# A change to a kernel

A Trainium2 kernel in Tile. Each change is traced through the code before it is run; then its result is given, and at the end why.

## The inputs

From the reference program:

~~~python
D_MODEL = 1024
BATCH = 1
SEQ = 1024
DEPTH = 1
CHUNK = 64
Q_BLOCK = 128
HEAD_DIM = 64
N_HEADS_SB = 8
N_HEADS_FOX = 8
D_SB = N_HEADS_SB * HEAD_DIM
D_FOX = N_HEADS_FOX * HEAD_DIM
N_BRANCH = 2
IN_SIZES = (D_SB, D_SB, D_SB, D_SB,
            D_FOX, D_FOX, D_FOX, D_FOX,
            N_HEADS_FOX,
            N_BRANCH * D_MODEL)
D_IN = sum(IN_SIZES)
EPS = 1e-6
NEG_BIG = -1e30
kernel_name = "hybrid_stickbreaking_fox_gated_block"
_drawn_inputs = setup_inputs
def setup_inputs(seed: int = 0) -> dict:
    key = jax.random.key(seed)
    ks = jax.random.split(key, 12)
    f32 = jnp.float32
    d = D_MODEL
    x = jax.random.normal(ks[0], (BATCH, SEQ, d), f32)
    c = jax.random.normal(ks[1], (BATCH, d), f32)
    w_ada = jax.random.normal(ks[2], (DEPTH, d, 3 * d), f32) * (0.5 * d ** -0.5)
    b_ada = 0.02 * jax.random.normal(ks[3], (DEPTH, 3 * d), f32)
    norm_g = 1.0 + 0.02 * jax.random.normal(ks[4], (DEPTH, d), f32)
    w_in = jax.random.normal(ks[5], (DEPTH, d, D_IN), f32) * d ** -0.5
    b_forget = jax.random.uniform(ks[6], (DEPTH, N_HEADS_FOX), f32, 1.0, 4.0)
    w_o_sb = jax.random.normal(ks[7], (DEPTH, D_SB, d), f32) * D_SB ** -0.5
    w_o_fox = jax.random.normal(ks[8], (DEPTH, D_FOX, d), f32) * D_FOX ** -0.5
    b_gate = 0.02 * jax.random.normal(ks[9], (DEPTH, N_BRANCH * d), f32)
    w_out = jax.random.normal(ks[10], (DEPTH, d, d), f32) * d ** -0.5
    final_g = 1.0 + 0.02 * jax.random.normal(ks[11], (d,), f32)
    return {"x": x, "c": c, "w_ada": w_ada, "b_ada": b_ada, "norm_g": norm_g,
            "w_in": w_in, "b_forget": b_forget, "w_o_sb": w_o_sb, "w_o_fox": w_o_fox,
            "b_gate": b_gate, "w_out": w_out, "final_g": final_g}
def setup_inputs(seed=0):
    import zlib
    import numpy as np
    out = dict(_drawn_inputs(seed))
    spreads = {}
    factors = {'b_ada': 3.693, 'norm_g': 6.929, 'b_gate': 8.0, 'final_g': 2.826}
    for name, (base, spread) in spreads.items():
        noise = np.random.default_rng([zlib.crc32(name.encode()), seed]).standard_normal(out[name].shape)
        drawn = base * np.exp(spread * noise) if base else spread * noise
        out[name] = __import__('jax').numpy.asarray(drawn.astype(out[name].dtype))
    for name, factor in factors.items():
        out[name] = (out[name] * factor).astype(out[name].dtype)
    return out
~~~

## The kernel

This version passes the check below.

~~~python
from contextlib import ExitStack
import concourse.bass as bass
import concourse.tile as tile
from concourse import mybir
from concourse.masks import make_identity
from concourse._compat import with_exitstack
F32 = mybir.dt.float32
F32R = mybir.dt.float32r
AF = mybir.ActivationFunctionType
ALU = mybir.AluOpType
PSUM = bass.MemoryType.PSUM
DRAM = bass.MemoryType.DRAM
P = 128
S = 1024
D = 1024
HD = 64
KB = D // P
TB = S // P
NEG_BIG = -1e30
EPS = 1e-6
QA, KA, VA, ZA, QB, KBCOL, VB, ZB = (512 * i for i in range(8))
FCOL = 4096
GCOL = 4104
@with_exitstack
def tile_hybrid_block(ctx, tc, x, c, w_ada, b_ada, norm_g, w_in, b_forget,
                      w_o_sb, w_o_fox, b_gate, w_out, final_g, out):
    nc = tc.nc
    x2 = x[0]
    out2 = out[0]
    wada = w_ada[0]
    win = w_in[0].rearrange("(kb p) n -> p kb n", p=P)
    wout = w_out[0]
    const = ctx.enter_context(tc.tile_pool(name="const", bufs=1))
    ps_z = ctx.enter_context(tc.tile_pool(name="ps_z", bufs=2, space=PSUM))
    ps_acc = ctx.enter_context(tc.tile_pool(name="ps_acc", bufs=2, space=PSUM))
    ps_tp = ctx.enter_context(tc.tile_pool(name="ps_tp", bufs=1, space=PSUM))
    ps_pv = ctx.enter_context(tc.tile_pool(name="ps_pv", bufs=1, space=PSUM))
    dram = ctx.enter_context(tc.tile_pool(name="dram", bufs=1, space=DRAM))
    zd = [dram.tile([P, S], F32, name=f"zd{i}") for i in range(8)]
    gd = [dram.tile([P, S], F32, name=f"gd{i}") for i in range(16)]
    yd = [dram.tile([P, S], F32, name=f"yd{i}") for i in range(8)]
    fd = dram.tile([8, S], F32, name="fd")
    gated = dram.tile([1, D], F32, name="gated")
    nc.scalar.preload_act_table_set("natural_log_exp_and_others")
    ident = const.tile([P, P], F32, name="ident")
    make_identity(nc, ident)
    ones = const.tile([P, 1], F32, name="ones")
    nc.vector.memset(ones, 1.0)
    rows = const.tile([56, P], F32, name="rows")
    nc.sync.dma_start(rows[0:8, :], c[0].rearrange("(j p) -> j p", p=P))
    nc.sync.dma_start(rows[8:24, :], b_ada[0, 0:2048].rearrange("(j p) -> j p", p=P))
    nc.sync.dma_start(rows[24:32, :], norm_g[0].rearrange("(j p) -> j p", p=P))
    nc.sync.dma_start(rows[32:48, :], b_gate[0].rearrange("(j p) -> j p", p=P))
    bfg = const.tile([8, 1], F32, name="bfg")
    nc.sync.dma_start(bfg, b_forget[0].rearrange("(h o) -> h o", o=1))
    cols = const.tile([P, 48], F32, name="cols")
    pt = ps_tp.tile([P, 512], F32, name="tp", tag="tp")
    nc.tensor.transpose(pt[:, :48], rows[:48, :], ident[:48, :48])
    nc.vector.tensor_copy(cols, pt[:, :48])
    cT = cols[:, 0:8]
    b_shift, b_scale = cols[:, 8:16], cols[:, 16:24]
    gT = cols[:, 24:32]
    bg = cols[:, 32:48]
    amul = const.tile([P, KB], F32, name="amul")
    ashf = const.tile([P, KB], F32, name="ashf")
    hpool = ctx.enter_context(tc.tile_pool(name="hpool", bufs=16))
    wpool = ctx.enter_context(tc.tile_pool(name="wpool", bufs=2))
    def h_tile(dt, name):
        return hpool.tile([P, S], dt, name=name, tag="h")
    hhi = [h_tile(F32R, "hhi") for k in range(KB)]
    hlo = [h_tile(F32R, "hlo") for k in range(KB)]
    def load_raw(src, shape, name="wraw"):
        raw = wpool.tile(shape, F32, name=name, tag="wraw", bufs=3)
        nc.sync.dma_start(raw, src)
        return raw
    def split(hi, lo, raw, pool=False):
        nc.scalar.copy(hi, raw)
        (nc.gpsimd if pool else nc.vector).tensor_sub(lo, raw, hi)
        return hi, lo
    def load_w(src, shape, pool=False):
        raw = load_raw(src, shape)
        whi = wpool.tile(shape, F32R, name="whi", tag="whi")
        wlo = wpool.tile(shape, F32R, name="wlo", tag="wlo")
        return split(whi, wlo, raw, pool)
    def wcol(col0):
        return win[:, :, col0:col0 + P]
    WSH = [P, KB, P]
    def mm3(ps, w, x, first, last):
        nc.tensor.matmul(ps, w[0], x[0], start=first, stop=False)
        nc.tensor.matmul(ps, w[0], x[1], start=False, stop=False)
        nc.tensor.matmul(ps, w[1], x[0], start=False, stop=last)
    def proj_mm(ps, w, hf, k, first, last):
        t = slice(hf * 512, hf * 512 + 512)
        mm3(ps, (w[0][:, k, :], w[1][:, k, :]), (hhi[k][:, t], hlo[k][:, t]), first, last)
    def newton_rsqrt(pool, r, a, n=1):
        u = pool.tile([P, n], F32, name="nwt", tag="nwt", bufs=2)
        nc.vector.tensor_mul(u, r, r)
        nc.vector.tensor_mul(u, u, a)
        nc.vector.tensor_scalar(u, u, -0.5, 1.5, ALU.mult, ALU.add)
        nc.vector.tensor_mul(r, r, u)
    with tc.tile_pool(name="start", bufs=1) as sp:
        xt = []
        for t in range(TB):
            xx = sp.tile([P, D], F32, name=f"x{t}")
            nc.sync.dma_start(xx, x2[t * P:(t + 1) * P, :])
            xt.append(xx)
        adas = {}
        def load_ada(k):
            ada = sp.tile([P, KB, 2, P], F32, name="ada", tag="ada", bufs=4)
            for j in range(2):
                nc.sync.dma_start(
                    ada[:, :, j, :],
                    wada[:, j * D + k * P: j * D + (k + 1) * P].rearrange("(q p) n -> p q n", p=P))
            adas[k] = ada
        raws = []
        for k, col in enumerate((QA, KA, VA)):
            raws.append(load_raw(wcol(col), WSH))
            load_ada(k)
        xnT = sp.tile([P, KB, S], F32, name="xnT")
        for t0, t1 in ((0, 3), (3, 6), (6, 8)):
            n = t1 - t0
            ssum = sp.tile([P, n], F32, name="ssum", tag="ssum", bufs=2)
            for t in range(t0, t1):
                sq = sp.tile([P, D], mybir.dt.bfloat16, name="sq")
                nc.scalar.activation(sq, xt[t], AF.Square, accum_out=ssum[:, t - t0:t - t0 + 1])
            inv = sp.tile([P, n], F32, name="inv", tag="inv", bufs=2)
            nc.vector.tensor_scalar(ssum, ssum, 1.0 / D, EPS, ALU.mult, ALU.add)
            nc.scalar.activation(inv, ssum, AF.Ln)
            nc.scalar.activation(inv, inv, AF.Exp, scale=-0.5)
            newton_rsqrt(sp, inv, ssum, n)
            for t in range(t0, t1):
                nc.vector.tensor_scalar(xt[t], xt[t], inv[:, t - t0:t - t0 + 1], None, ALU.mult)
                pt = ps_z.tile([P, S], F32, name="z", tag="z")
                for k in range(KB):
                    nc.tensor.transpose(pt[:, k * P:(k + 1) * P], xt[t][:, k * P:(k + 1) * P], ident)
                for b, copy in ((0, nc.vector.tensor_copy), (1, nc.scalar.copy)):
                    copy(xnT[:, 4 * b:4 * b + 4, t * P:(t + 1) * P],
                         pt[:, b * 512:(b + 1) * 512].rearrange("p (a b) -> p a b", a=4))
        first_w = []
        for i, raw in enumerate(raws):
            pool, nm = (wpool, ("whi", "wlo")) if i < 2 else (sp, ("vhi", "vlo"))
            first_w.append(split(pool.tile(WSH, F32R, name=nm[0]), pool.tile(WSH, F32R, name=nm[1]), raw, True))
        def modulate(k):
            if k not in adas:
                load_ada(k)
            ada = adas[k]
            am = sp.tile([P, 2, 2, P], F32, name="am", tag="am", bufs=2)
            for q in range(KB):
                o = am[:, q % 2]
                if q < 2:
                    nc.vector.tensor_scalar(o, ada[:, q], cT[:, q:q + 1], None, ALU.mult)
                else:
                    nc.vector.scalar_tensor_tensor(o, ada[:, q], cT[:, q:q + 1], o, ALU.mult, ALU.add)
            pm = ps_pv.tile([P, 512], F32, name="pv", tag="pv")
            for j in range(2):
                for i in range(2):
                    nc.tensor.matmul(pm[:, j:j + 1], am[:, i, j, :], ones, start=i == 0, stop=i == 1)
            nc.vector.tensor_add(ashf[:, k:k + 1], pm[:, 0:1], b_shift[:, k:k + 1])
            nc.vector.tensor_add(amul[:, k:k + 1], pm[:, 1:2], b_scale[:, k:k + 1])
            nc.vector.scalar_tensor_tensor(amul[:, k:k + 1], amul[:, k:k + 1], 1.0, gT[:, k:k + 1],
                                           ALU.add, ALU.mult)
            h32 = xnT[:, k, :]
            nc.scalar.activation(h32, h32, AF.Identity, bias=ashf[:, k:k + 1], scale=amul[:, k:k + 1])
            split(hhi[k], hlo[k], h32, pool=True)
        za = [ps_z.tile([P, S], F32, name="z", tag="z") for _ in range(2)]
        accs = [[z[:, 0:512], z[:, 512:1024]] for z in za]
        accs.append([ps_acc.tile([P, 512], F32, name="acc", tag="acc") for _ in range(2)])
        for k in range(2):
            modulate(k)
        for k in range(KB):
            if k + 2 < KB:
                modulate(k + 2)
            for w, a in zip(first_w, accs):
                for hf in range(2):
                    proj_mm(a[hf], w, hf, k, k == 0, k == KB - 1)
    class Filler:
        def __init__(self):
            self.units, self.debt = [], 0.0
        def add(self, units):
            self.units += units
        def run(self, steps):
            self.debt += steps
            while self.units and self.debt >= 0.5:
                if next(self.units[0], None) is None:
                    self.units.pop(0)
                else:
                    self.debt -= 1.0
            if not self.units:
                self.debt = 0.0
    filler = Filler()
    at = ctx.enter_context(tc.tile_pool(name="attn", bufs=1, reuse_waits="tile"))
    qs, ks, kx, vv, fb = {}, {}, {}, {}, {}
    def split_rows(dst, src, r, t, scale):
        own, oth = slice(r, r + HD), slice(HD - r, P - r)
        if scale == 1.0:
            nc.scalar.copy(dst[own, t], src[own, :])
            nc.vector.tensor_sub(dst[oth, t], src[own, :], dst[own, t])
        else:
            nc.scalar.activation(dst[own, t], src[own, :], AF.Copy, scale=scale)
            nc.vector.scalar_tensor_tensor(dst[oth, t], src[own, :], scale, dst[own, t],
                                           ALU.mult, ALU.subtract)
    def evac_q(p, hf, ps):
        t = slice(hf * 512, hf * 512 + 512)
        for j in range(2):
            if hf == 0:
                qs[p, j] = at.tile([P, S], F32R, name="qs", tag="qs", bufs=3)
            split_rows(qs[p, j], ps, j * HD, t, HD ** -0.5)
    def evac_k(p, hf, ps):
        t = slice(hf * 512, hf * 512 + 512)
        for j in range(2):
            if hf == 0:
                ks[p, j] = at.tile([P, S], F32R, name="ks", tag="ks", bufs=3)
                kx[p, j] = at.tile([P, S], F32R, name="kx", tag="kx", bufs=3)
            split_rows(ks[p, j], ps, j * HD, t, 1.0)
            nc.gpsimd.dma_start(kx[p, j][0:HD, t], ks[p, j][HD:P, t])
            nc.gpsimd.dma_start(kx[p, j][HD:P, t], ks[p, j][0:HD, t])
    def evac_v(p, hf, ps):
        if hf == 0:
            vv[p] = at.tile([P, TB, 2, P], F32R, name="vv", tag="vv", bufs=2)
        vt = at.tile([P, 512], F32, name="vt", tag="vt", bufs=1)
        nc.scalar.copy(vt, ps)
        pt = ps_tp.tile([P, 512], F32, name="tp", tag="tp")
        for j in range(4):
            nc.tensor.transpose(pt[:, j * P:(j + 1) * P], vt[:, j * P:(j + 1) * P], ident)
        src = pt.rearrange("p (a b d) -> p a b d", a=4, b=2)
        dst = vv[p][:, hf * 4:hf * 4 + 4]
        split(dst[:, :, :, 0:HD], dst[:, :, :, HD:P], src)
    stg = [None]
    def sigmoid(o, z):
        nc.scalar.activation(o, z, AF.Abs)
        nc.scalar.activation(o, o, AF.Exp, scale=-1.0)
        nc.scalar.activation(o, o, AF.Ln, bias=1.0)
        nc.vector.scalar_tensor_tensor(o, z, 0.0, o, ALU.min, ALU.subtract)
        nc.scalar.activation(o, o, AF.Exp)
    def evac_z(p, hf, ps):
        t = slice(hf * 512, hf * 512 + 512)
        if hf == 0:
            stg[0] = at.tile([P, S], F32, name="stg", tag="stg", bufs=1)
        o = stg[0][:, t]
        nc.vector.tensor_copy(o, ps)
        tmp = at.tile([P, 512], F32, name="sgt", tag="vt", bufs=1)
        sigmoid(tmp, o)
        nc.gpsimd.tensor_mul(o, o, tmp)
        if hf == 1:
            nc.sync.dma_start(zd[p], stg[0])
    def evac_g(j, hf, ps):
        t = slice(hf * 512, hf * 512 + 512)
        if hf == 0:
            stg[0] = at.tile([P, S], F32, name="stg", tag="stg", bufs=1)
        o = stg[0][:, t]
        if j < 8:
            tmp = at.tile([P, 512], F32, name="sgt", tag="vt", bufs=1)
            nc.vector.tensor_scalar(tmp, ps, bg[:, j:j + 1], None, ALU.add)
            sigmoid(o, tmp)
        else:
            nc.vector.tensor_scalar(o, ps, bg[:, j:j + 1], None, ALU.add)
        if hf == 1:
            nc.sync.dma_start(gd[j], stg[0])
    def acc_tile():
        return ps_acc.tile([P, 512], F32, name="acc", tag="acc")
    def proj(col0, evac, arg):
        box = []
        def unit(hf):
            if hf == 0:
                box.append(load_w(wcol(col0), WSH))
            ps = acc_tile()
            for k in range(KB):
                proj_mm(ps, box[0], hf, k, k == 0, k == KB - 1)
                yield 1
            evac(arg, hf, ps)
        return [unit(0), unit(1)]
    def qcol(p):
        return (QA if p < 4 else QB) + (p % 4) * P
    def proj_qk(p):
        return proj(qcol(p), evac_q, p) + proj(qcol(p) + 512, evac_k, p)
    def proj_v(p):
        return proj(qcol(p) + 1024, evac_v, p)
    def proj_z(p):
        return proj(qcol(p) + 1536, evac_z, p)
    def proj_g(j):
        return proj(GCOL + j * P, evac_g, j)
    def forget_gates():
        fraw = at.tile([P, KB, 8], F32, name="fraw")
        nc.sync.dma_start(fraw, win[:, :, FCOL:FCOL + 8])
        wf = at.tile([P, KB, 40], F32R, name="wf", tag="pw", bufs=6)
        nc.vector.memset(wf.bitcast(F32), 0.0)
        split(wf[:, :, 0:8], wf[:, :, 32:40], fraw)
        fl = at.tile([8, S], F32, name="fl", tag="fb", bufs=2)
        for hf in range(2):
            t = slice(hf * 512, hf * 512 + 512)
            ps = acc_tile()
            for k in range(KB):
                nc.tensor.matmul(ps[:40], wf[:, k, :], hhi[k][:, t], start=k == 0, stop=False)
                nc.tensor.matmul(ps[:40], wf[:, k, :], hlo[k][:, t], start=False, stop=k == KB - 1)
            f0 = at.tile([8, 512], F32, name="f0", tag="vt", bufs=1)
            nc.scalar.activation(f0, ps[32:40, :], AF.Identity, bias=bfg)
            nc.vector.tensor_add(fl[:, t], ps[0:8, :], f0)
        fa = at.tile([8, S], F32, name="fa", tag="fb", bufs=2)
        nc.scalar.activation(fa, fl, AF.Abs)
        nc.scalar.activation(fa, fa, AF.Exp, scale=-1.0)
        nc.scalar.activation(fa, fa, AF.Ln, bias=1.0)
        nc.vector.scalar_tensor_tensor(fa, fl, 0.0, fa, ALU.min, ALU.subtract)
        nc.vector.tensor_tensor_scan(fl, fa, fa, 0.0, ALU.add, ALU.bypass)
        nc.vector.tensor_scalar(fl, fl, -1.0, None, ALU.mult)
        nc.sync.dma_start(fd, fl)
    def residual_gate():
        acc = at.tile([P, D], F32, name="gacc", tag="fb", bufs=2)
        for k in range(KB):
            ar = load_raw(wada[k * P:(k + 1) * P, 2 * D:3 * D], [P, D])
            if k == 0:
                nc.vector.tensor_scalar(acc, ar, cT[:, 0:1], None, ALU.mult)
            else:
                nc.vector.scalar_tensor_tensor(acc, ar, cT[:, k:k + 1], acc, ALU.mult, ALU.add)
        row = at.tile([1, D], F32, name="grow", tag="fb", bufs=2)
        nc.sync.dma_start(row, b_ada[0:1, 2 * D:3 * D])
        for hf in range(2):
            t = slice(hf * 512, hf * 512 + 512)
            ps = acc_tile()
            nc.tensor.matmul(ps[:1], ones, acc[:, t], start=True, stop=True)
            nc.vector.tensor_add(row[:, t], ps[:1], row[:, t])
        nc.sync.dma_start(gated, row)
    def scores(p, j, i):
        n = (i + 1) * P
        nq = max(n, 256)
        z = ps_z.tile([P, S], F32, name="z", tag="z")
        nch = 1 if nq <= 512 else 2
        w = nq // nch
        tq = slice(i * P, (i + 1) * P)
        for ch in range(nch):
            s = slice(ch * w, ch * w + w)
            o = z[:, ch * 512:ch * 512 + w]
            nc.tensor.matmul(o, qs[p, j][:, tq], ks[p, j][:, s], start=True, stop=False)
            nc.tensor.matmul(o, qs[p, j][:, tq], kx[p, j][:, s], start=False, stop=True)
        if nch == 1:
            return z[:, :n], (lambda tl: tl[:, :n])
        return (z.rearrange("p (a b) -> p a b", a=2)[:, :, :w],
                lambda tl: tl[:, :n].rearrange("p (a b) -> p a b", a=2))
    def block_sb(p, j, i):
        n = (i + 1) * P
        dg = slice(i * P, n)
        z, v3 = scores(p, j, i)
        L = at.tile([P, S], F32, name="pw", tag="pw", bufs=6)
        nc.scalar.activation(v3(L), z, AF.Abs)
        nc.scalar.activation(L[:, :n], L[:, :n], AF.Exp, scale=-1.0)
        nc.scalar.activation(L[:, :n], L[:, :n], AF.Ln, bias=1.0)
        nc.vector.scalar_tensor_tensor(v3(L), z, 0.0, v3(L), ALU.max, ALU.add)
        nc.gpsimd.affine_select(L[:, dg], L[:, dg], [[-1, P]], ALU.is_gt, 0.0, base=0, channel_multiplier=1)
        nc.vector.tensor_tensor_scan(L[:, :n][:, ::-1],
                                     L[:, :n][:, ::-1], L[:, :n][:, ::-1], 0.0, ALU.add, ALU.bypass)
        nc.gpsimd.affine_select(L[:, dg], L[:, dg], [[-1, P]], ALU.is_gt, -NEG_BIG, base=0, channel_multiplier=1)
        nc.vector.tensor_tensor(v3(L), z, v3(L), ALU.subtract)
        nc.scalar.activation(L[:, :n], L[:, :n], AF.Exp)
        return L
    last_exp = [None]
    def block_fox(p, j, i):
        n = (i + 1) * P
        dg = slice(i * P, n)
        z, v3 = scores(p, j, i)
        F = fb[p, j]
        nc.gpsimd.affine_select(F[:, dg], F[:, dg], [[-1, P]], ALU.is_ge, NEG_BIG, base=0, channel_multiplier=1)
        L = at.tile([P, S], F32, name="pw", tag="pw", bufs=6)
        mx = at.tile([P, 1], F32, name="mx", tag="mx", bufs=4)
        nc.vector.tensor_tensor_reduce(v3(L), z, v3(F), 1.0, -3.0e38, ALU.add, ALU.max, mx)
        nc.vector.tensor_scalar(mx, mx, -1.0, None, ALU.mult)
        sm = at.tile([P, 1], F32, name="sm", tag="sm", bufs=4)
        last_exp[0] = nc.scalar.activation(L[:, :n], L[:, :n], AF.Exp, bias=mx, accum_out=sm)
        nc.vector.reciprocal(sm, sm)
        nc.vector.tensor_scalar(L[:, :n], L[:, :n], sm, None, ALU.mult)
        return L
    def pv(p, j, m, w0, w1, steps):
        rows_ = slice(j * HD, (j + 1) * HD)
        tcol = slice(m * 256, (m + 1) * 256)
        y2 = ps_pv.tile([P, 512], F32, name="pv", tag="pv")[:, :256]
        for g in range(m + 1):
            pt = ps_tp.tile([P, 512], F32, name="tp", tag="tp")
            hl = at.tile([P, 2, 512], F32R, name="pt", tag="pt", bufs=4)
            hi, lo = hl[:, 0, :], hl[:, 1, :]
            s0 = 2 * g * P
            if g < m:
                for b in range(2):
                    for a, w in enumerate((w0, w1)):
                        nc.tensor.transpose(pt[:, (2 * b + a) * P:(2 * b + a + 1) * P],
                                            w[:, s0 + b * P:s0 + (b + 1) * P], ident)
                live = slice(0, 512)
                off = (0, 256)
            else:
                nc.gpsimd.memset(hl[:, :, 0:P].bitcast(F32), 0.0)
                nc.tensor.transpose(pt[:, P:2 * P], w1[:, s0 + P:s0 + 2 * P], ident)
                nc.tensor.transpose(pt[:, 2 * P:3 * P], w0[:, s0:s0 + P], ident)
                nc.tensor.transpose(pt[:, 3 * P:4 * P], w1[:, s0:s0 + P], ident)
                live = slice(P, 512)
                off = (256, 0)
            split(hi[:, live], lo[:, live], pt[:, live])
            filler.run(steps)
            for b in range(2):
                v = vv[p][:, 2 * g + b, j, :]
                r = slice(off[b], off[b] + 256)
                nc.tensor.matmul(y2, v, hi[:, r], start=g == 0 and b == 0, stop=False)
                nc.tensor.matmul(y2, v, lo[:, r], start=False, stop=g == m and b == 1)
        tmp = at.tile([HD, 256], F32, name="y2t", tag="y2t", bufs=2)
        nc.scalar.copy(tmp, y2[HD:P, :])
        yt = at.tile([P, 256], F32, name="yT", tag="yT", bufs=2)[rows_, :]
        nc.vector.tensor_add(yt, y2[0:HD, :], tmp)
        if p < 7:
            nc.sync.dma_start(yd[p][rows_, tcol], yt)
        else:
            nc.vector.tensor_mul(yt, yt, zs7[0][rows_, tcol])
            split(yg[7][0][rows_, tcol], yg[7][1][rows_, tcol], yt)
    def attention(p, j, steps, between=None):
        block = block_sb if p < 4 else block_fox
        if p >= 4:
            h = (p - 4) * 2 + j
            fb[p, j] = at.tile([P, S], F32, name="fb", tag="fb", bufs=2)
            nc.sync.dma_start(fb[p, j], fd[h:h + 1, :].to_broadcast((P, S)))
        prev = None
        for m in range(3, -1, -1):
            w1 = block(p, j, 2 * m + 1)
            w0 = block(p, j, 2 * m)
            if prev is not None:
                pv(*prev, steps / 10.0)
            prev = (p, j, m, w0, w1)
            if m == 3:
                filler.run(steps / 10.0)
        pv(*prev, steps / 10.0)
    yg, zs7, mA, merged, g1 = {}, [None], [], [], {}
    def gate_branch(p, hi, lo):
        yr = load_raw(yd[p], [P, S])
        zr = load_raw(zd[p], [P, S])
        nc.vector.tensor_mul(yr, yr, zr)
        yg[p] = split(hi, lo, yr)
    def gate_a():
        for p in range(4):
            gate_branch(p, h_tile(F32R, "yah"), h_tile(F32R, "yal"))
        for n in range(8):
            g = h_tile(F32, "mA")
            nc.sync.dma_start(g, gd[n])
            mA.append(g)
    def gate_b4():
        zs7[0] = at.tile([P, S], F32, name="zs7", tag="qs", bufs=3)
        nc.sync.dma_start(zs7[0], zd[7])
        yg[7] = (at.tile([P, S], F32R, name="y7h", tag="ks", bufs=3),
                 at.tile([P, S], F32R, name="y7l", tag="kx", bufs=3))
        t = at.tile([P, 2, S], F32R, name="y4", tag="vv", bufs=2)
        gate_branch(4, t[:, 0, :], t[:, 1, :])
    def gate_b(p):
        gate_branch(p, at.tile([P, S], F32R, name="ybh", tag="ks", bufs=3),
                    at.tile([P, S], F32R, name="ybl", tag="kx", bufs=3))
    wo = [w_o_sb[0].rearrange("(kb p) n -> p kb n", p=P), w_o_fox[0].rearrange("(kb p) n -> p kb n", p=P)]
    def out_mm(ps, w, n, br, t):
        for k in range(4):
            y = yg[br * 4 + k]
            c0 = slice((n % 2) * P, (n % 2) * P + P)
            mm3(ps, (w[0][:, k, c0], w[1][:, k, c0]), (y[0][:, t], y[1][:, t]), k == 0, k == 3)
            yield 1
    def out_a():
        box = []
        def unit(n, hf):
            if hf == 0 and n % 2 == 0:
                box.append(load_w(wo[0][:, :, n * P:(n + 2) * P], [P, 4, 2 * P]))
            t = slice(hf * 512, hf * 512 + 512)
            ps = acc_tile()
            yield from out_mm(ps, box[-1], n, 0, t)
            nc.vector.tensor_mul(mA[n][:, t], ps, mA[n][:, t])
        return [unit(n, hf) for n in range(8) for hf in range(2)]
    MTAGS = [("pw", 6)] * 6 + [("pt", 4)] * 4 + [("qs", 3)] * 3 + [("fb", 2)] * 2 + [("stg", 1)]
    wsp = []
    def load_wout():
        k = len(wsp)
        raw = load_raw(wout[k * P:(k + 1) * P, :], [P, D])
        wsp.append(split(h_tile(F32R, "woh"), h_tile(F32R, "wol"), raw))
    def out_b():
        for n in range(8):
            if n % 2 == 0:
                w = load_w(wo[1][:, :, n * P:(n + 2) * P], [P, 4, 2 * P])
            g = load_raw(gd[8 + n], [P, S])
            with tc.issue_after(last_exp[0].ins):
                nc.scalar.activation(g, g, AF.Sigmoid)
            hl = []
            for i in range(2):
                tag, nb = MTAGS[2 * n + i]
                hl.append(at.tile([P, S], F32R, name="mrg", tag=tag, bufs=nb))
            ps = ps_z.tile([P, S], F32, name="z", tag="z")
            for hf in range(2):
                t = slice(hf * 512, hf * 512 + 512)
                for _ in out_mm(ps[:, t], w, n, 1, t):
                    pass
                nc.vector.tensor_mul(g[:, t], ps[:, t], g[:, t])
                nc.gpsimd.tensor_add(mA[n][:, t], mA[n][:, t], g[:, t])
                split(hl[0][:, t], hl[1][:, t], mA[n][:, t])
            merged.append(hl)
            for _ in range((1, 1, 1, 1, 1, 0, 1, 2)[n]):
                load_wout()
    for hf in range(2):
        evac_q(0, hf, accs[0][hf])
        evac_k(0, hf, accs[1][hf])
        evac_v(0, hf, accs[2][hf])
    zg = [u for p in range(4) for u in proj_z(p)]
    zg += [u for j in range(8, 16) for u in proj_g(j)]
    zg += [u for p in range(4, 8) for u in proj_z(p)]
    zg += [u for j in range(8) for u in proj_g(j)]
    share = [(4, 2), (3, 2), (2, 1), (2, 1), (2, 1), (2, 1), (1, 0)]
    assert sum(a + b for a, b in share) == 24
    def once(fn, *a):
        fn(*a)
        return
        yield
    for p in range(7):
        n0, n1 = share[p]
        filler.add(proj_v(p + 1) + zg[:2 * n0])
        if p == 2:
            filler.add([once(forget_gates)])
        if p == 3:
            filler.add([once(residual_gate)])
        attention(p, 0, 16 * (1 + n0))
        filler.run(1000)
        filler.add(proj_qk(p + 1) + zg[2 * n0:2 * (n0 + n1)])
        zg = zg[2 * (n0 + n1):]
        attention(p, 1, 16 * (2 + n1))
        filler.run(1000)
    gate_a()
    gate_b4()
    filler.add(out_a())
    attention(7, 0, 26)
    filler.add([once(gate_b, 5)])
    attention(7, 1, 26)
    gate_b(6)
    filler.run(1000)
    out_b()
    gf = at.tile([P, 2, D], F32, name="gf", tag="vv", bufs=2)
    gate, fg = gf[:, 0, :], gf[:, 1, :]
    nc.sync.dma_start(gate, gated.to_broadcast((P, D)))
    nc.sync.dma_start(fg, final_g.rearrange("(o n) -> o n", o=1).to_broadcast((P, D)))
    for t in range(TB):
        tt = slice(t * P, (t + 1) * P)
        xr = load_raw(x2[tt, :], [P, D])
        ps = ps_z.tile([P, D], F32, name="z", tag="z")
        for hf in range(2):
            n = slice(hf * 512, hf * 512 + 512)
            for k in range(KB):
                mm3(ps[:, n], (merged[k][0][:, tt], merged[k][1][:, tt]), (wsp[k][0][:, n], wsp[k][1][:, n]),
                    k == 0, k == KB - 1)
        r = wpool.tile([P, D], F32, name="r", tag="whi")
        nc.vector.tensor_mul(r, ps, gate)
        nc.vector.tensor_add(r, r, xr)
        ssum = at.tile([P, 1], F32, name="ssum", tag="mx", bufs=4)
        nc.scalar.activation(xr, r, AF.Square, accum_out=ssum)
        inv = at.tile([P, 1], F32, name="inv", tag="sm", bufs=4)
        nc.vector.tensor_scalar(ssum, ssum, 1.0 / D, EPS, ALU.mult, ALU.add)
        nc.scalar.activation(inv, ssum, AF.Sqrt)
        nc.vector.reciprocal(inv, inv)
        newton_rsqrt(at, inv, ssum)
        nc.vector.scalar_tensor_tensor(r, r, inv, fg, ALU.mult, ALU.mult)
        nc.sync.dma_start(out2[tt, :], r)
_INS = ['x', 'c', 'w_ada', 'b_ada', 'norm_g', 'w_in', 'b_forget', 'w_o_sb', 'w_o_fox', 'b_gate', 'w_out', 'final_g']
_OUTS = [((1, 1024, 1024), 'float32')]
def kernel(**inputs):
    import numpy as _np
    import concourse.bacc as _bacc
    import concourse.tile as _tile
    from concourse import mybir as _mybir
    from concourse.bass_utils import run_bass_kernel_spmd as _run
    nc = _bacc.Bacc("TRN2", target_bir_lowering=False, num_devices=1)
    arrays, args = {}, []
    for name in _INS:
        a = _np.ascontiguousarray(inputs[name])
        arrays[f"in_{name}_dram"] = a
        args.append(nc.dram_tensor(f"in_{name}_dram", a.shape, _mybir.dt.from_np(a.dtype), kind="ExternalInput").ap())
    for i, (shape, dtype) in enumerate(_OUTS):
        dt = _mybir.dt.from_np(_np.dtype(dtype))
        args.append(nc.dram_tensor(f"out_{i}_dram", shape, dt, kind="ExternalOutput").ap())
    with _tile.TileContext(nc) as tc:
        tile_hybrid_block(tc, *args)
    r = _run(nc, [arrays], core_ids=[0])
    got = tuple(r.results[0][f"out_{i}_dram"] for i in range(len(_OUTS)))
    return got[0]
~~~

## The check

Each version is built for the chip and then run in the instruction-level simulator with its race detector on. The run must end, and the outputs must be finite and agree with the reference within bounds. A version can fail by a data race, a semaphore race, a deadlock, NaN or inf, wrong values, a read of memory that it has not written, or a refusal by the build. The simulator fills memory that was never written with NaN and refuses most reads of bytes that still belong to an earlier tile. Tile gives a tile its slot at its first write; tiles of one tag take their slots in the order in which the code first writes them, while other ready work may be reordered; a deadlock over slots is found when the kernel is built. The race detector takes semaphore waits and drains, with what follows from them, as order. Queue order serves between TensorE's matmuls and transposes, except in the row-tile case below; on another engine it does not order a compute instruction's write after an earlier compute instruction's read, whatever the distance. It also counts as data races, when nothing orders them, two engines on one PSUM bank and 32-partition quadrant, reads included; two matmuls from different row tiles of one tiling mode into one bank and quadrant; and two Pool instructions in which different Q7 cores both read or both write the same 16 partitions, the cores being counted from each operand's start partition. A wait on an engine's compute instruction covers its earlier compute instructions. Most reads of SBUF or PSUM bytes last written under another tensor's name are refused, padding included.

## Change 1, to the kernel above

~~~diff
--- before.py
+++ after.py
@@ -36,7 +36,6 @@
     ps_tp = ctx.enter_context(tc.tile_pool(name="ps_tp", bufs=1, space=PSUM))
     ps_pv = ctx.enter_context(tc.tile_pool(name="ps_pv", bufs=1, space=PSUM))
     dram = ctx.enter_context(tc.tile_pool(name="dram", bufs=1, space=DRAM))
-    zd = [dram.tile([P, S], F32, name=f"zd{i}") for i in range(8)]
     gd = [dram.tile([P, S], F32, name=f"gd{i}") for i in range(16)]
     yd = [dram.tile([P, S], F32, name=f"yd{i}") for i in range(8)]
     fd = dram.tile([8, S], F32, name="fd")
@@ -173,20 +172,36 @@
             for w, a in zip(first_w, accs):
                 for hf in range(2):
                     proj_mm(a[hf], w, hf, k, k == 0, k == KB - 1)
+    class Unit:
+        def __init__(self, gen, load=None):
+            self.gen, self.load = gen, load
+        def preload(self):
+            if self.load is not None:
+                self.load()
+                self.load = None
     class Filler:
         def __init__(self):
-            self.units, self.debt = [], 0.0
-        def add(self, units):
-            self.units += units
+            self.units, self.debt, self.last = [], 0.0, None
         def run(self, steps):
             self.debt += steps
-            while self.units and self.debt >= 0.5:
-                if next(self.units[0], None) is None:
+            while self.units and self.debt >= 0.5 and self.last is not False:
+                u = self.units[0]
+                u.preload()
+                for v in self.units[1:3]:
+                    if v.load is not None:
+                        v.preload()
+                        break
+                if next(u.gen, None) is None:
                     self.units.pop(0)
+                    if u is self.last:
+                        self.last = False
                 else:
                     self.debt -= 1.0
-            if not self.units:
+        def finish(self, unit):
+            if unit in self.units:
                 self.debt = 0.0
+            while unit in self.units:
+                self.run(1.0)
     filler = Filler()
     at = ctx.enter_context(tc.tile_pool(name="attn", bufs=1, reuse_waits="tile"))
     qs, ks, kx, vv, fb = {}, {}, {}, {}, {}
@@ -232,17 +247,16 @@
         nc.scalar.activation(o, o, AF.Ln, bias=1.0)
         nc.vector.scalar_tensor_tensor(o, z, 0.0, o, ALU.min, ALU.subtract)
         nc.scalar.activation(o, o, AF.Exp)
+    zs, zunit = {}, {}
     def evac_z(p, hf, ps):
         t = slice(hf * 512, hf * 512 + 512)
         if hf == 0:
-            stg[0] = at.tile([P, S], F32, name="stg", tag="stg", bufs=1)
-        o = stg[0][:, t]
+            zs[p] = at.tile([P, S], F32, name="zs", tag="zs" if p < 7 else "stg", bufs=1)
+        o = zs[p][:, t]
         nc.vector.tensor_copy(o, ps)
         tmp = at.tile([P, 512], F32, name="sgt", tag="vt", bufs=1)
         sigmoid(tmp, o)
         nc.gpsimd.tensor_mul(o, o, tmp)
-        if hf == 1:
-            nc.sync.dma_start(zd[p], stg[0])
     def evac_g(j, hf, ps):
         t = slice(hf * 512, hf * 512 + 512)
         if hf == 0:
@@ -261,14 +275,12 @@
     def proj(col0, evac, arg):
         box = []
         def unit(hf):
-            if hf == 0:
-                box.append(load_w(wcol(col0), WSH))
             ps = acc_tile()
             for k in range(KB):
                 proj_mm(ps, box[0], hf, k, k == 0, k == KB - 1)
                 yield 1
             evac(arg, hf, ps)
-        return [unit(0), unit(1)]
+        return [Unit(unit(0), lambda: box.append(load_w(wcol(col0), WSH))), Unit(unit(1))]
     def qcol(p):
         return (QA if p < 4 else QB) + (p % 4) * P
     def proj_qk(p):
@@ -280,7 +292,7 @@
     def proj_g(j):
         return proj(GCOL + j * P, evac_g, j)
     def forget_gates():
-        fraw = at.tile([P, KB, 8], F32, name="fraw")
+        fraw = at.tile([P, KB, 8], F32, name="fraw", tag="y2t", bufs=2)
         nc.sync.dma_start(fraw, win[:, :, FCOL:FCOL + 8])
         wf = at.tile([P, KB, 40], F32R, name="wf", tag="pw", bufs=6)
         nc.vector.memset(wf.bitcast(F32), 0.0)
@@ -397,14 +409,15 @@
                 r = slice(off[b], off[b] + 256)
                 nc.tensor.matmul(y2, v, hi[:, r], start=g == 0 and b == 0, stop=False)
                 nc.tensor.matmul(y2, v, lo[:, r], start=False, stop=g == m and b == 1)
+        filler.finish(zunit[p])
         tmp = at.tile([HD, 256], F32, name="y2t", tag="y2t", bufs=2)
         nc.scalar.copy(tmp, y2[HD:P, :])
         yt = at.tile([P, 256], F32, name="yT", tag="yT", bufs=2)[rows_, :]
         nc.vector.tensor_add(yt, y2[0:HD, :], tmp)
+        nc.gpsimd.tensor_mul(yt, yt, zs[p][rows_, tcol])
         if p < 7:
             nc.sync.dma_start(yd[p][rows_, tcol], yt)
         else:
-            nc.vector.tensor_mul(yt, yt, zs7[0][rows_, tcol])
             split(yg[7][0][rows_, tcol], yg[7][1][rows_, tcol], yt)
     def attention(p, j, steps, between=None):
         block = block_sb if p < 4 else block_fox
@@ -422,12 +435,9 @@
             if m == 3:
                 filler.run(steps / 10.0)
         pv(*prev, steps / 10.0)
-    yg, zs7, mA, merged, g1 = {}, [None], [], [], {}
+    yg, mA, merged = {}, [], []
     def gate_branch(p, hi, lo):
-        yr = load_raw(yd[p], [P, S])
-        zr = load_raw(zd[p], [P, S])
-        nc.vector.tensor_mul(yr, yr, zr)
-        yg[p] = split(hi, lo, yr)
+        yg[p] = split(hi, lo, load_raw(yd[p], [P, S]), p % 2 == 1)
     def gate_a():
         for p in range(4):
             gate_branch(p, h_tile(F32R, "yah"), h_tile(F32R, "yal"))
@@ -436,8 +446,6 @@
             nc.sync.dma_start(g, gd[n])
             mA.append(g)
     def gate_b4():
-        zs7[0] = at.tile([P, S], F32, name="zs7", tag="qs", bufs=3)
-        nc.sync.dma_start(zs7[0], zd[7])
         yg[7] = (at.tile([P, S], F32R, name="y7h", tag="ks", bufs=3),
                  at.tile([P, S], F32R, name="y7l", tag="kx", bufs=3))
         t = at.tile([P, 2, S], F32R, name="y4", tag="vv", bufs=2)
@@ -452,26 +460,31 @@
             c0 = slice((n % 2) * P, (n % 2) * P + P)
             mm3(ps, (w[0][:, k, c0], w[1][:, k, c0]), (y[0][:, t], y[1][:, t]), k == 0, k == 3)
             yield 1
+    def wo_load(br, n):
+        return load_w(wo[br][:, :, n * P:(n + 2) * P], [P, 4, 2 * P])
     def out_a():
         box = []
         def unit(n, hf):
-            if hf == 0 and n % 2 == 0:
-                box.append(load_w(wo[0][:, :, n * P:(n + 2) * P], [P, 4, 2 * P]))
             t = slice(hf * 512, hf * 512 + 512)
             ps = acc_tile()
-            yield from out_mm(ps, box[-1], n, 0, t)
+            yield from out_mm(ps, box[n // 2], n, 0, t)
             nc.vector.tensor_mul(mA[n][:, t], ps, mA[n][:, t])
-        return [unit(n, hf) for n in range(8) for hf in range(2)]
+        def load(n):
+            return lambda: box.append(wo_load(0, n))
+        return [Unit(unit(n, hf), load(n) if hf == 0 and n % 2 == 0 else None) for n in range(8) for hf in range(2)]
     MTAGS = [("pw", 6)] * 6 + [("pt", 4)] * 4 + [("qs", 3)] * 3 + [("fb", 2)] * 2 + [("stg", 1)]
     wsp = []
     def load_wout():
         k = len(wsp)
         raw = load_raw(wout[k * P:(k + 1) * P, :], [P, D])
         wsp.append(split(h_tile(F32R, "woh"), h_tile(F32R, "wol"), raw))
+    wnext = [None]
     def out_b():
         for n in range(8):
             if n % 2 == 0:
-                w = load_w(wo[1][:, :, n * P:(n + 2) * P], [P, 4, 2 * P])
+                w = wnext[0]
+                if n < 6:
+                    wnext[0] = wo_load(1, n + 2)
             g = load_raw(gd[8 + n], [P, S])
             with tc.issue_after(last_exp[0].ins):
                 nc.scalar.activation(g, g, AF.Sigmoid)
@@ -494,36 +507,50 @@
         evac_q(0, hf, accs[0][hf])
         evac_k(0, hf, accs[1][hf])
         evac_v(0, hf, accs[2][hf])
-    zg = [u for p in range(4) for u in proj_z(p)]
-    zg += [u for j in range(8, 16) for u in proj_g(j)]
-    zg += [u for p in range(4, 8) for u in proj_z(p)]
-    zg += [u for j in range(8) for u in proj_g(j)]
-    share = [(4, 2), (3, 2), (2, 1), (2, 1), (2, 1), (2, 1), (1, 0)]
-    assert sum(a + b for a, b in share) == 24
     def once(fn, *a):
-        fn(*a)
-        return
-        yield
+        def gen():
+            fn(*a)
+            return
+            yield
+        return Unit(gen())
+    gs = [proj_g(j) for j in list(range(8, 16)) + list(range(8))]
+    shares = [(2, 1), (2, 1), (2, 1), (2, 1), (1, 1), (0, 1), (0, 1)]
+    plan = {}
     for p in range(7):
-        n0, n1 = share[p]
-        filler.add(proj_v(p + 1) + zg[:2 * n0])
+        n0, n1 = shares[p]
+        a = proj_z(p) + proj_v(p + 1)
+        zunit[p] = a[1]
+        b = proj_qk(p + 1)
+        for _ in range(n0):
+            a += gs.pop(0)
+        for _ in range(n1):
+            b += gs.pop(0)
         if p == 2:
-            filler.add([once(forget_gates)])
+            a.append(once(forget_gates))
         if p == 3:
-            filler.add([once(residual_gate)])
-        attention(p, 0, 16 * (1 + n0))
-        filler.run(1000)
-        filler.add(proj_qk(p + 1) + zg[2 * n0:2 * (n0 + n1)])
-        zg = zg[2 * (n0 + n1):]
-        attention(p, 1, 16 * (2 + n1))
-        filler.run(1000)
+            a.append(once(residual_gate))
+        if p == 6:
+            b += proj_z(7)
+            zunit[7] = b[-1]
+        plan[p, 0], plan[p, 1] = a, b
+    assert not gs
+    tail_a = out_a()
+    for key in sorted(plan):
+        filler.units += plan[key]
+    for p in range(7):
+        for j in range(2):
+            filler.last = plan[p, j][-1]
+            attention(p, j, 8 * len(plan[p, j]))
+            filler.finish(plan[p, j][-1])
+            filler.last = None
     gate_a()
     gate_b4()
-    filler.add(out_a())
+    filler.units += tail_a
     attention(7, 0, 26)
-    filler.add([once(gate_b, 5)])
+    filler.units.append(once(gate_b, 5))
     attention(7, 1, 26)
     gate_b(6)
+    wnext[0] = wo_load(1, 0)
     filler.run(1000)
     out_b()
     gf = at.tile([P, 2, D], F32, name="gf", tag="vv", bufs=2)
~~~

### Trace

1. The hunks, in order.
 - `zd` (eight DRAM tiles) goes.
 - `Unit` and a new `Filler` arrive: weight preload (tags `wraw` 3, `whi`/`wlo` 2), a stop marker `last`, and `finish`.
 - `evac_z` keeps its result in SBUF as `zs[p]`, tag `zs` (1 slot), or `stg` for p=7.
 - `proj` moves its load into `Unit`.
 - `fraw` moves to tag `y2t`.
 - `pv` calls `filler.finish(zunit[p])` and adds `nc.gpsimd.tensor_mul(yt, yt, zs[p][rows_, tcol])` for every p.
 - `gate_branch` loads only `yd` and splits on Pool for odd p.
 - `zs7` goes.
 - `out_a` gets preloaded weights through `Unit`, `out_b` through `wnext`.
 - The driver builds a fixed `plan`.

2. Space. The pool `attn`, per partition: qs, ks and kx 12 KiB each, vv 16, vt 2, stg 4, pw 24, fb 8, pt 16, y2t 2, yT 2, zs 4. That is 114 KiB, plus mx 128, sm 128 and nwt 64 bytes. hpool is 64 KiB; wpool is 12+8+8 = 28 KiB. The constants are 512+32+512+32+192+32+32 = 1344 bytes. The total is 210944+320+1344 = 212608 bytes against about 208 KiB, so a few hundred bytes remain. `fraw` in its own tag would have cost 256 more. The sum fits, though any small reserve of the builder is not visible.

3. Does `Filler` terminate? `finish` loops `while unit in self.units: self.run(1.0)`, and `run` does nothing once `last` is False. For p=0, `zunit[0]` is `a[1]`, ahead of `plan[0,0][-1]`, so it pops before the marker can turn False. For p=6, `zunit[7]=b[-1]` is itself the marker. In attention 7 it is no longer in `units`. The loops end.

4. Counts. `shares` gives n0 = 2+2+2+2+1+0+0 = 9 and n1 = 7, together 16, as many as `gs` holds. All `gd` tiles are written before `gate_a` reads them.

5. Can the weight preload lock the two `whi` slots? At unit(0) of X, X is loaded and `units[2]` is the next unit(0), so both slots fill. The following load comes at unit(0) of that next projection, after X's last matmul has been emitted. With a `once` unit between, the load comes one unit later. The slots rotate with the reads.

6. `wnext[0] = wo_load(1, 0)` stands before `filler.run(1000)`. `out_a` has 16·4 = 64 steps. Two attentions at 26 grant 11·2.6 each, about 57, plus any leftover debt. The fourth weight group starts at step 48, so all four loads precede `wo_load(1,0)`, which takes the third group's slot, already read. `out_b` then loads n+2 into the fourth group's slot after the final run. No cycle.

7. The lifetime of `zs`. `evac_z(p)` first writes with a DVE copy in `plan[p,0]`. The marker keeps z(p+1) out until `attention(p+1,0)`, after every `pv` of p has been emitted. One slot suffices. `zs[7]` sits in `stg` after the last `evac_g`; the merged tile n=7, i=1 takes `stg` after attention 7. By the end of the first `pv` (m=3), five grants (6.4 each for p=0) exceed the 16 steps of z there, and for any p `finish` covers the rest, so the bytes are written under this name before the read. For p=7 both halves are written at the end of `plan[6,1]`.

8. Ring tags at the end. Without `zs7`, qs only loses a user. ks holds ks[7,0], ks[7,1] and y7h; y5 and y6 take the first two after their attentions. `fraw` in y2t is [128,64] fp32, 256 bytes in a 1024-byte slot, read at once by `split`. This closes.

9. The new Pool multiply. All operands are in SBUF, so PSUM access is not at issue. For j=0, `rows_` is 0:64: cores 0–3 on partitions 0–63, as in any full-width Pool instruction. For j=1, `rows_` is 64:128. Counted from the operand's start partition, as the check counts, core 0 has 64–79, core 1 has 80–95, and so on.

10. Which Pool instructions neighbour it? `nc.gpsimd.affine_select(L[:, dg], ...)` covers 128 partitions, so core 4 reads and writes 64–79. The same holds for `nc.gpsimd.memset(hl[:, :, 0:P]...)` and the multiply in `evac_z`. In the previous kernel every Pool compute instruction started at partition 0, so cores and partitions always agreed; the only `yt` multiply ran on VectorE. The question is whether waits separate the new one from its neighbours.

11. Those before it: the multiply waits for the DVE add into `yt`, which follows DVE reads of earlier `L` tiles and so waits on Pool's earlier selects. Many of these are ordered.

12. Those after it, p=0, j=1: `pv` of m=3 ends with the multiply; then come the blocks of m=1. Their `affine_select` waits for the DVE maximum-add on `L`, which depends on ScalarE and scores, not on the multiply. The consumer of `yt` is a store on the sync queue, whose `yT` slot returns two `pv` calls later. No data wait runs from the multiply to the next select. The Trainium skill's GPSIMD page says consecutive Pool instructions are no barrier between Q7 cores: one core starts its share of the next while others still work. So, unless a wait stands between them, core 0 may write `yt` on 64–79 while core 4 writes `L` on 64–79.

13. Do the bytes have to coincide? `yt` and `L` are different tiles. The check names different cores that "both read or both write the same 16 partitions" and counts reads too, which reads as a partition rule, not a byte rule. If the detector wanted shared bytes, the only shared operand is `zs`, whose Pool writer lies an attention earlier with DVE waits between, and this place would be ordered. The literal wording covers the select after the multiply in each j=1 head.

14. The odd-p split in `gate_branch` runs on Pool over 128 partitions with operands in SBUF; no new core pattern, except next to the j=1 multiplies of p=6 and p=7.

15. Weighing: slots, loops, values and lifetimes hold, and space holds by a few hundred bytes. The likely first failure is the half-width Pool multiply at partition 64, followed by full-width Pool work with no wait between. The forecast is a data race; the doubt is whether the detector counts partitions or bytes.

Verdict before the run: it fails with a data race (chance of passing: 42 in 100).

### Result

The version passed the check.

## Why change 1 passed

A near version deadlocked:

~~~text
DeadlockException: Deadlock detected!
Tile zs_3713 (needed by I-3714, InstTensorCopy from kernel.py::253) is waiting for a slot of tag 'zs' (without tag= or offset=, a tile's tag is its name) of pool 'attn' (bufs=1); all of that tag's slots are held by zs_2746.
Tile acc_3810 (needed by I-3811, InstMatmult from kernel.py::88) is waiting for a slot of tag 'acc' (without tag= or offset=, a tile's tag is its name) of pool 'ps_acc' (bufs=2); all of that tag's slots are held by acc_3664, acc_3722.
[cut]
~~~

From that version to this one:

~~~diff
--- before.py
+++ after.py
@@ -182,8 +182,8 @@
     class Filler:
         def __init__(self):
-            self.units, self.debt = [], 0.0
+            self.units, self.debt, self.last = [], 0.0, None
         def run(self, steps):
             self.debt += steps
-            while self.units and self.debt >= 0.5:
+            while self.units and self.debt >= 0.5 and self.last is not False:
                 u = self.units[0]
                 u.preload()
@@ -194,10 +194,13 @@
                 if next(u.gen, None) is None:
                     self.units.pop(0)
+                    if u is self.last:
+                        self.last = False
                 else:
                     self.debt -= 1.0
         def finish(self, unit):
+            if unit in self.units:
+                self.debt = 0.0
             while unit in self.units:
                 self.run(1.0)
-            self.debt = 0.0
     filler = Filler()
     at = ctx.enter_context(tc.tile_pool(name="attn", bufs=1, reuse_waits="tile"))
@@ -245,5 +248,5 @@
         nc.vector.scalar_tensor_tensor(o, z, 0.0, o, ALU.min, ALU.subtract)
         nc.scalar.activation(o, o, AF.Exp)
-    zs = {}
+    zs, zunit = {}, {}
     def evac_z(p, hf, ps):
         t = slice(hf * 512, hf * 512 + 512)
@@ -407,4 +410,5 @@
                 nc.tensor.matmul(y2, v, hi[:, r], start=g == 0 and b == 0, stop=False)
                 nc.tensor.matmul(y2, v, lo[:, r], start=False, stop=g == m and b == 1)
+        filler.finish(zunit[p])
         tmp = at.tile([HD, 256], F32, name="y2t", tag="y2t", bufs=2)
         nc.scalar.copy(tmp, y2[HD:P, :])
@@ -516,4 +520,5 @@
         n0, n1 = shares[p]
         a = proj_z(p) + proj_v(p + 1)
+        zunit[p] = a[1]
         b = proj_qk(p + 1)
         for _ in range(n0):
@@ -527,4 +532,5 @@
         if p == 6:
             b += proj_z(7)
+            zunit[7] = b[-1]
         plan[p, 0], plan[p, 1] = a, b
     assert not gs
@@ -534,6 +540,8 @@
     for p in range(7):
         for j in range(2):
+            filler.last = plan[p, j][-1]
             attention(p, j, 8 * len(plan[p, j]))
             filler.finish(plan[p, j][-1])
+            filler.last = None
     gate_a()
     gate_b4()
~~~

The place most easily broken is the single `zs` slot together with the two `acc` slots. `evac_z` writes `zs[p]` under `tag="zs" if p < 7 else "stg", bufs=1`, and the last reader of `zs[p]` is the multiply in the final `pv` of `attention(p, 1, ...)`. If the filler emits z(p+1) earlier than that, its first write `nc.vector.tensor_copy(o, ps)` needs a slot still owed to later readers.

The near version ran so: I-3714, an InstTensorCopy, waited for tag `zs` held by zs_2746, and an `acc` tile waited behind acc_3664 and acc_3722. Likely the blocked copy could not release its accumulator, so the projections behind it had none; the message is cut before the cycle closes.

Two things keep this version right. `filler.last = plan[p, j][-1]` with `and self.last is not False` stops the filler at the end of each half's plan, so for p < 6 z(p+1) is emitted only in `attention(p + 1, 0, ...)`; z(7), in tag `stg`, belongs to `plan[6, 1]`. `filler.finish(zunit[p])`, before the multiply, makes both halves of `zs[p]` written before they are read. The rule, slots given at first write in code order per tag, is in the check's text; the message shows a first write waiting for such a slot.

The trace in hindsight. The forecast of a data race in step 15 and the verdict were wrong. They rest on step 12, "No data wait runs from the multiply to the next select", and on step 13, which read the Pool rule as the check words it, by the same 16 partitions, although `yt` and `L` are different tiles. By the check's wording the detector counts this pair when nothing orders it, so what failed is likely step 12, which took the lack of a data wait for the lack of any wait: the built program orders the two instructions, though nothing printed shows that wait. Step 13 itself saw that shared bytes would leave only `zs`, whose Pool writer the DVE waits order, and chose the other reading, that of the check's wording. The pass shows the checker reported nothing here; it settles nothing about the chip.

Step 9 is right: for rows 64:128, cores counted from the start partition do differ from those of a full-width instruction.

Step 3 calls `zunit[7]` a marker that is gone in attention 7, which is right. Step 7 named the line that really decides the case, the marker that keeps z(p+1) out, and closed it correctly.

To carry over. When work emitted by a filler first writes a tile of a one-slot tag, check that it cannot be emitted before the old tile's last reader; and for Pool cores counted from different start partitions, look for a wait between two instructions that use the same 16 partitions.
